# A change to a kernel

A Trainium2 kernel in Tile. Each change is traced through the code before it is run; then its result is given, and at the end why.

## The inputs

From the reference program:

~~~python
D_MODEL = 1024
BATCH = 1
SEQ = 1024
DEPTH = 1
N_MEM = 256
EPS = 1e-6
SSD_D_INNER = D_MODEL
SSD_HEAD_DIM = 64
SSD_HEADS = SSD_D_INNER // SSD_HEAD_DIM
SSD_GROUPS = 4
SSD_HEADS_PER_GROUP = SSD_HEADS // SSD_GROUPS
SSD_STATE = 128
SSD_CONV = 4
SSD_CHUNK = 128
SSD_CONV_DIM = SSD_D_INNER + 2 * SSD_GROUPS * SSD_STATE
DIL_PAIRS = ((128, 1), (512, 4), (2048, 16))
DIL_HEADS_PER_GROUP = 4
DIL_HEAD_DIM = 64
DIL_HEADS = len(DIL_PAIRS) * DIL_HEADS_PER_GROUP
DIL_WIDTH = DIL_HEADS * DIL_HEAD_DIM
DIL_OUT_WIDTH = DIL_HEADS_PER_GROUP * DIL_HEAD_DIM
MEM_HEADS = 4
MEM_HEAD_DIM = 192
MEM_WIDTH = MEM_HEADS * MEM_HEAD_DIM
ROPE_THETA = 500000.0
ROPE_FRACTION = 4
PEER_HEADS = 8
PEER_N_KEYS = 128
PEER_EXPERTS = PEER_N_KEYS * PEER_N_KEYS
PEER_QUERY_DIM = 256
PEER_TOPK = 16
PEER_BLOCK = 64
N_BRANCHES = 3
OFF_Z = 0
OFF_XBC = OFF_Z + SSD_D_INNER
OFF_DT = OFF_XBC + SSD_CONV_DIM
OFF_DQ = OFF_DT + SSD_HEADS
OFF_DK = OFF_DQ + DIL_WIDTH
F32 = jnp.float32
~~~

The reference program's inputs, by name, type and shape:

~~~text
x: float32 [1, 1024, 1024]
mem: float32 [1, 256, 1024]
positions: int32 [1, 1024]
norm_mix_w: float32 [1, 1024]
w_in: float32 [1, 1024, 9232]
ssd_conv_w: float32 [1, 4, 2048]
ssd_conv_b: float32 [1, 2048]
ssd_dt_bias: float32 [1, 16]
ssd_a_log: float32 [1, 16]
ssd_d: float32 [1, 16]
ssd_norm_w: float32 [1, 1024]
dil_q_norm_w: float32 [1, 64]
dil_k_norm_w: float32 [1, 64]
mem_norm_w: float32 [1, 1024]
w_mem_kv: float32 [1, 1024, 1536]
mem_q_norm_w: float32 [1, 192]
mem_k_norm_w: float32 [1, 192]
w_ssd_br: float32 [1, 1024, 1024]
w_dil_br: float32 [1, 256, 1024]
w_mem_br: float32 [1, 768, 1024]
w_out: float32 [1, 1024, 1024]
norm_ffn_w: float32 [1, 1024]
peer_w_query: float32 [1, 1024, 2048]
peer_sub_keys: float32 [1, 8, 2, 128, 128]
peer_down: float32 [1, 16384, 1024]
peer_up: float32 [1, 16384, 1024]
~~~

## The kernel

This version passes the check below. Parts that the changes do not touch are left out, as marked.

~~~python
import math
from contextlib import ExitStack
import numpy as np
import concourse.bass as bass
import concourse.tile as tile
from concourse import mybir
from concourse._compat import with_exitstack
F32 = mybir.dt.float32
F32R = mybir.dt.float32r
I32 = mybir.dt.int32
U32 = mybir.dt.uint32
AF = mybir.ActivationFunctionType
ALU = mybir.AluOpType
AX = mybir.AxisListType
P = 128
D = 1024
S = 1024
HB = 512
NT = 4
NMEM = 256
EPS = 1e-6
OFF_Z = 0
OFF_XBC = 1024
OFF_DT = 3072
OFF_DQ = 3088
OFF_DK = OFF_DQ + 768
OFF_DV = OFF_DK + 768
OFF_MQ = OFF_DV + 768
OFF_GATE = OFF_MQ + 768
TOPK = 16
PAIRS = [(a, min(TOPK, TOPK // (a + 1))) for a in range(TOPK)]
NCAND = sum(n for _, n in PAIRS)
NEG = -1e30
SLAB = 528
C_ID, C_LE, C_GT, C_MCUR, C_MPREV, C_M3C, C_M3P, C_Q2 = 0, 128, 256, 384, 512, 640, 768, 896
C_SEL, C_INV = 1408, 1432
N_CST = 1440
K_ID, K_IOTA, N_KEEP = 0, 128, 256
V_MIX, V_FFN, V_MEM, V_SSD, V_CW, V_CB, V_D = 0, 8, 16, 24, 32, 96, 112
N_VEC = 120
R_DTB, R_ALOG, R_DQ, R_DK, R_MQ, R_MK = 0, 16, 32, 96, 160, 352
N_ROW = 544
# ... lines 43 to 65 left out
GATHERED = [0, 1, 4, 5]
DENSE = [2, 3, 6, 7]
ND = len(DENSE)
LAG = 10
NDS = 20
GROUP = 4
WT = 16
PACE = 1.55
@with_exitstack
def tile_hybrid_block(ctx: ExitStack, tc: tile.TileContext, keep_d, cst_d, vec_d, row_d, pos_d, xT_d, memT_d, w_in, w_mem_kv,
                      w_ssd_br, w_dil_br, w_mem_br, w_out, w_query, subk_d, down_d, up_d, downT_d, out, taps=None):
    nc = tc.nc
    count = [0]
    pe_us = [0.0]
    def pool(name, stack=ctx, space=None, side="left"):
        kw = {"space": space} if space else {"side": side, "reuse_waits": "tile"}
        return stack.enter_context(tc.tile_pool(name=name, bufs=1, **kw))
    fixed = pool("fixed")
# ... lines 84 to 91 left out
    early_stack = front_stack.enter_context(ExitStack())
    ffix = pool("ffix", front_stack, side="right")
    fsmall = pool("fsmall", front_stack, side="right")
    slabs = pool("slabs", front_stack, side="right")
    early = [pool("early", early_stack, space=bass.MemoryType.PSUM)]
    def new(pl, shape, dt, tag, bufs):
        count[0] += 1
        return pl.tile(shape, dt, tag=tag, name=f"{tag}_{count[0]}", bufs=bufs)
    NSL = 32
    def slab(dt=F32, width=512):
        return new(slabs, [P, SLAB], dt, "slab", NSL)[:, :width]
    def uslab(dt=F32, width=512):
        return new(upool, [P, 512], dt, "uslab", 16)[:, :width]
    def tiny(n, dt=F32, tag="tiny", bufs=24):
        return new(small, [P, 64], dt, tag, bufs)[:, :n]
    def tiny2(n, dt=F32, tag="tiny2", bufs=6):
        return new(fsmall if tag in ("tiny2", "dt") else small, [P, 128 if tag == "tiny2" else n], dt, tag, bufs)[:, :n]
    def gtiny(n, dt, tag, bufs):
        return new(gsmall, [P, n], dt, tag, bufs)[:, :n]
    def big_ps():
        return new(psum, [P, 512], F32, "mm", 4)
    def ps():
        count[0] += 1
        if early and count[0] % 2:
            return new(early[0], [P, 512], F32, "e", 2)
        return new(psum, [P, 512], F32, "s", 2)
    def cost(ap, rate):
        n = 1
        for x in ap.shape[1:]:
            n *= x
        pe_us[0] += rate * max(n, 64) / 2400.0
    def mm(o, lhsT, rhs, **kw):
        cost(o, 4 if rhs.dtype == F32 else 1)
        nc.tensor.matmul(o, lhsT, rhs, **kw)
    def tr(o, x, i):
        cost(o, 2)
        nc.tensor.transpose(o, x, i)
    def tap(name, index, ap):
        if taps and name in taps:
            nc.sync.dma_start(taps[name][index], ap)
    keep = fixed.tile([P, N_KEEP], F32, name="keep")
    nc.sync.dma_start(keep, keep_d)
    vec = fixed.tile([P, N_VEC], F32, name="vec")
# ... lines 135 to 137 left out
    cst = ffix.tile([P, N_CST], F32, name="cst")
    nc.sync.dma_start(cst, cst_d)
    row = ffix.tile([P, N_ROW], F32, name="row")
    nc.sync.dma_start(row, row_d.partition_broadcast(P))
    pos_i = ffix.tile([P, 8], I32, name="pos_i")
# ... lines 143 to 145 left out
    ones = ffix.tile([P, P], F32, name="ones")
    nc.gpsimd.memset(ones, 1.0)
    last_w = [None]
    def after_weights():
        return tc.issue_after(last_w[0].ins) if last_w[0] is not None else ExitStack()
    def par(*jobs):
        alive = {i: 0.0 for i in range(len(jobs))}
        got = [None] * len(jobs)
        while alive:
            i = min(alive, key=alive.get)
            try:
                next(jobs[i][0])
                alive[i] += 1.0 / jobs[i][1]
                yield
            except StopIteration as e:
                got[i] = e.value
                del alive[i]
        return got
    def some(gen, n):
        for _ in range(n):
            if next(gen, "end") == "end":
                return
            yield
    def chain(*gens):
        got = []
        for g in gens:
            got.append((yield from g))
        return got
    def rsqrt(src, n, mul, add):
# ... lines 175 to 181 left out
        for _ in range(3):
# ... lines 183 to 186 left out
    def split(src, hi, lo):
        nc.scalar.copy(hi, src)
        nc.vector.tensor_tensor(out=lo, in0=src, in1=hi.bitcast(F32), op=ALU.subtract)
    def rms_bcast(chunks, ntile, inv_n, eps):
        w = ntile * P
        ss = ps()
        for k, c in enumerate(chunks):
            s = slab(width=w)
            nc.scalar.activation(out=s, in_=c, func=AF.Square)
            for i in range(ntile):
                mm(ss[:, i:i + 1], s[:, i * P:(i + 1) * P], ones[:, 0:1], start=k == 0 and i == 0, stop=k == len(chunks) - 1,
                   skip_group_check=True)
        r = rsqrt(ss[:, 0:ntile], ntile, inv_n, eps)
        b = ps()
        for i in range(ntile):
            mm(b[:, i * P:(i + 1) * P], r[:, i:i + 1].to_broadcast([P, P]), ident, start=True, stop=True)
        return b[:, 0:w]
    def weight_block(w, cols, k0, nk):
        width = sum(n for _, n in cols)
        def block(dt, tag, bufs):
            return new(wpool, [P, 512], dt, tag, bufs)[:, 0:nk * width].rearrange("p (k c) -> p k c", k=nk)
        raw = block(F32, "wraw", 4)
        at = 0
# ... lines 210 to 216 left out
    def mm_feat(w, cols, nk, act, evac):
        width = sum(n for _, n in cols)
        step = 512 // width
        nout = width // P
        acc = [big_ps() for _ in range(nout)]
        for k0 in range(0, nk, step):
            hi, lo = weight_block(w, cols, k0, step)
# ... lines 224 to 234 left out
    def mm_tok(w, cols, nk, act, pick, ntile, evac):
        width = sum(n for _, n in cols)
        step = 512 // width
        acc = [big_ps() for _ in range(ntile)]
        for k0 in range(0, nk, step):
            hi, lo = weight_block(w, cols, k0, step)
# ... lines 241 to 251 left out
    def natural(ap, i):
        return ap[:, i * P:(i + 1) * P]
    def by4(ap, i):
        return ap[:, i:HB:4]
    picks = [natural, by4, by4]
    cos16 = ffix.tile([P, 8, 16], F32, name="cos16")
    sin16 = ffix.tile([P, 8, 16], F32, name="sin16")
# ... lines 259 to 275 left out
    PI = 3.1415925
    for src, dst, at in ((quarter, cos16, 0), (ang, sin16, 8)):
# ... lines 278 to 281 left out
    cw = ffix.tile([P, 80], F32, name="cw")
    nc.vector.tensor_scalar(out=cw, in0=vec[:, V_CW:V_CW + 80], scalar1=0.5, scalar2=None, op0=ALU.mult)
    a_neg = ffix.tile([P, 16], F32, name="a_neg")
    nc.scalar.activation(out=a_neg, in_=row[:, R_ALOG:R_ALOG + 16], func=AF.Exp)
    nc.vector.tensor_scalar(out=a_neg, in0=a_neg, scalar1=-1.0, scalar2=None, op0=ALU.mult)
    mqk = ffix.tile([P, 192], F32, name="mqk")
    nc.vector.tensor_tensor(out=mqk, in0=row[:, R_MQ:R_MQ + 192], in1=row[:, R_MK:R_MK + 192], op=ALU.mult)
    halo = ffix.tile([P, 16, 3], F32, name="halo")
    state = ffix.tile([P, 4, 256], F32, name="state")
    nc.gpsimd.memset(halo, 0.0)
    nc.gpsimd.memset(state, 0.0)
    def norm_u(src_d, t0, width, vcol):
        xs = []
        for k in range(8):
            x = slab(width=width)
            with after_weights():
                nc.sync.dma_start(x, src_d[k * P:(k + 1) * P, t0:t0 + width])
            xs.append(x)
        b = rms_bcast(xs, width // P, 1.0 / D, EPS)
        for k in range(8):
            nc.vector.scalar_tensor_tensor(xs[k], xs[k], vec[:, vcol + k:vcol + k + 1], b, op0=ALU.mult, op1=ALU.mult)
        return xs
    def split_u(xs):
        u = []
        for x in xs:
            hi, lo = uslab(F32R), uslab(F32R)
            split(x, hi, lo)
            u.append((hi, lo))
        return u
    y_park = dram.tile([2, 16, P, HB], F32, name="y_park")
    Y_AT = [0, 8, 10]
    Y_N = [8, 2, 6]
    W_BR = [w_ssd_br, w_dil_br, w_mem_br]
    def park_y(hf, b, k, y):
        nc.sync.dma_start(y_park[hf, Y_AT[b] + k], y)
    def gated(hf, u, q, b, merged):
        gate = [None] * 4
        def take_gate(c, p):
            gate[c] = slab()
            nc.scalar.activation(out=gate[c], in_=p, func=AF.Tanh, scale=0.5)
        def take_branch(c, p):
            if merged[4 * q + c] is None:
                merged[4 * q + c] = gate[c]
                nc.vector.scalar_tensor_tensor(gate[c], gate[c], 1.0, p, op0=ALU.add, op1=ALU.mult)
            else:
                nc.vector.scalar_tensor_tensor(gate[c], gate[c], 1.0, p, op0=ALU.add, op1=ALU.mult)
                m = merged[4 * q + c]
                nc.gpsimd.tensor_tensor(out=m, in0=m, in1=gate[c], op=ALU.add)
        yield from mm_feat(w_in, [(OFF_GATE + b * D + q * 512, 512)], 8, u, take_gate)
        yield from mm_feat(W_BR[b], [(q * 512, 512)], Y_N[b], Splitter(Y_N[b], lambda k: y_park[hf, Y_AT[b] + k]), take_branch)
    class Splitter:
        def __init__(self, n, chunk, loads=True):
            self.n, self.chunk, self.loads = n, chunk, loads
            self.raw, self.done = {}, {}
        def fetch(self, k):
            if k < self.n and k not in self.raw:
                self.raw[k] = slab()
                with after_weights():
                    nc.sync.dma_start(self.raw[k], self.chunk(k))
        def __getitem__(self, k):
            if k not in self.done:
                if self.loads:
                    self.fetch(k)
                    self.fetch(k + 1)
                hi, lo = slab(F32R), slab(F32R)
                split(self.raw.pop(k) if self.loads else self.chunk(k), hi, lo)
                self.raw[k] = None
                self.done = {k: (hi, lo)}
            return self.done[k]
    def ssd_dt(hf, u):
        raw = new(wpool, [P, 128], F32, "wdt", 1)
        raw3 = raw.rearrange("p (k c) -> p k c", k=8)
        last_w[0] = nc.sync.dma_start(raw3, w_in[:, OFF_DT:OFF_DT + 16].rearrange("(k p) c -> p k c", p=P))
        dhi = new(wpool, [P, 128], F32R, "wdth", 1)
        dlo = new(wpool, [P, 128], F32R, "wdtl", 1)
        split(raw, dhi, dlo)
        dps = ps()
        for i in range(NT):
            for k in range(8):
# ... lines 361 to 388 left out
        nc.vector.tensor_tensor(out=da.rearrange("p (i h) -> p i h", h=16), in0=dt.rearrange("p (i h) -> p i h", h=16),
                                in1=a_neg.unsqueeze(1).to_broadcast([P, NT, 16]), op=ALU.mult)
        cps = ps()
        mm(cps[:, 0:64], gt, da, start=True, stop=True)
        mm(cps[:, 64:128], ones, da, start=True, stop=True)
        dec = new(fsmall, [P, 128], F32, "dec", 2)
        nc.scalar.activation(out=dec, in_=cps[:, 0:128], func=AF.Exp)
        tap("dt", (hf,), dt)
        yield
        return dt, da, dec
    def ssd_proj(hf, u, g):
        xbc = [None] * 4
        fid = [2 * g, 2 * g + 1, 8 + g, 12 + g]
        def take_xbc(c, pst):
# ... lines 403 to 417 left out
            nc.vector.scalar_tensor_tensor(acc, t, 1.0, acc, op0=ALU.add, op1=ALU.mult)
            tap("xbc", (slice(f * P, (f + 1) * P), slice(hf * HB, hf * HB + HB)), acc)
        yield from mm_feat(w_in, [(OFF_XBC + 256 * g, 256), (OFF_XBC + 1024 + 128 * g, 128), (OFF_XBC + 1536 + 128 * g, 128)], 8, u, take_xbc)
        sz = [None] * 2
        def take_z(c, pst):
            sz[c] = slab()
            nc.scalar.activation(out=sz[c], in_=pst, func=AF.Tanh, scale=0.5)
            nc.vector.scalar_tensor_tensor(sz[c], sz[c], 1.0, pst, op0=ALU.add, op1=ALU.mult)
        yield from mm_feat(w_in, [(OFF_Z + 256 * g, 256)], 8, u, take_z)
        return xbc, sz
    def ssd_scan(hf, g, dts, proj):
        (dt, da, dec), (xbc, sz) = dts, proj
        y = [slab(), slab()]
        bT, cT = xbc[2], xbc[3]
        for c in range(NT):
            cols = slice(c * P, (c + 1) * P)
            hs = slice(c * 16 + 4 * g, c * 16 + 4 * g + 4)
            tp = ps()
            tr(tp[:, 0:128], xbc[0][:, cols], ident)
            tr(tp[:, 128:256], xbc[1][:, cols], ident)
# ... lines 438 to 441 left out
            nc.vector.tensor_tensor(out=xd[:, 256:512].rearrange("p (h d) -> p h d", h=4), in0=xd[:, 0:256].rearrange("p (h d) -> p h d", h=4),
                                    in1=dec[:, hs].unsqueeze(2).to_broadcast([P, 4, 64]), op=ALU.mult)
            btok = new(fsmall, [P, 256], F32, "btok", 2)
            nc.scalar.copy(btok[:, 0:128], tp[:, 256:384])
            G = slab()
            G3 = G.rearrange("p (h s) -> p h s", h=4)
            nc.gpsimd.tensor_tensor(out=G3, in0=le.unsqueeze(1).to_broadcast([P, 4, P]),
                                    in1=da[:, hs].unsqueeze(2).to_broadcast([P, 4, P]), op=ALU.mult)
            sg = ps()
            mm(sg, gt, G, start=True, stop=True)
            L = slab()
            nc.scalar.activation(out=L, in_=sg, func=AF.Exp)
            ac = ps()
            mm(ac, ones, G, start=True, stop=True)
            nc.scalar.activation(out=G, in_=ac, func=AF.Exp)
            cb = ps()
            mm(cb[:, 0:128], bT[:, cols], cT[:, cols], start=True, stop=True)
            nc.vector.tensor_tensor(out=btok[:, 128:256], in0=cb[:, 0:128], in1=le, op=ALU.mult)
            L3 = L.rearrange("p (h s) -> p h s", h=4)
            nc.vector.tensor_tensor(out=L3, in0=L3, in1=btok[:, 128:256].unsqueeze(1).to_broadcast([P, 4, P]), op=ALU.mult)
            nc.gpsimd.tensor_tensor(out=G3, in0=G3, in1=cT[:, cols].unsqueeze(1).to_broadcast([P, 4, P]), op=ALU.mult)
            yp = ps()
            for h in range(4):
                o = yp[64 * (h % 2):64 * (h % 2) + 64, (h // 2) * P:(h // 2 + 1) * P]
                mm(o, xd[:, h * 64:(h + 1) * 64], L3[:, h, :], start=True, stop=False, skip_group_check=True)
                mm(o, state[:, g, h * 64:(h + 1) * 64], G3[:, h, :], start=False, stop=True, skip_group_check=True)
            for q in range(2):
                nc.vector.scalar_tensor_tensor(y[q][:, cols], xbc[q][:, cols], vec[:, V_D + 2 * g + q:V_D + 2 * g + q + 1],
                                               yp[:, q * P:(q + 1) * P], op0=ALU.mult, op1=ALU.add)
            sp = ps()
            mm(sp[:, 0:256], btok[:, 0:128], xd[:, 256:512], start=True, stop=True)
            st3 = state[:, g, :].rearrange("p (h d) -> p h d", h=4)
# ... lines 474 to 480 left out
        for q in range(2):
            nc.vector.scalar_tensor_tensor(y[q], y[q], vec[:, V_SSD + 2 * g + q:V_SSD + 2 * g + q + 1], b, op0=ALU.mult, op1=ALU.mult)
            tap("yssd", (slice((2 * g + q) * P, (2 * g + q + 1) * P), slice(hf * HB, hf * HB + HB)), y[q])
            park_y(hf, 0, 2 * g + q, y[q])
    kv = {}
    kv_park = dram.tile([3, P, 4, 512], F32, name="kv_park")
    def dil_project(hf, u, g):
        qk = [None] * NT
        ss = tiny(32)
        def take_qk(i, pst):
            qk[i] = slab()
            nc.scalar.copy(qk[i], pst)
            sq = slab()
            nc.scalar.activation(out=sq, in_=pst, func=AF.Square)
            nc.vector.tensor_reduce(out=ss[:, i * 8:(i + 1) * 8], in_=sq.rearrange("p (h d) -> p h d", d=64), axis=AX.X, op=ALU.add)
# ... lines 496 to 511 left out
        def take_v(i, pst):
            nc.scalar.copy(vs[i // 2][:, (i % 2) * 256:(i % 2) * 256 + 256], pst)
        yield from mm_tok(w_in, [(OFF_DV + 256 * g, 256)], 8, u, picks[g], NT, take_v)
        qkT = []
        for ch in range(4):
            tp = ps()
            for i in range(NT):
                tr(tp[:, i * P:(i + 1) * P], qk[i][:, ch * P:(ch + 1) * P], ident)
            dst = slab()
            nc.scalar.copy(dst, tp)
            qkT.append(dst)
            yield
        for i in range(NT):
# ... lines 525 to 534 left out
    def kv_load(g):
        ts = []
        for n in range(4 if g else 1):
            t = slab()
            with after_weights():
                nc.sync.dma_start(t, kv_park[g, :, n, :])
            ts.append(t)
        if g == 0:
            kv[0, 0, "last"] = ([ts[0][:, 0:128], ts[0][:, 128:256]], ts[0][:, 256:512])
        else:
            for i in range(NT):
                kv[0, g, i] = ([picks[g](k, i) for k in ts[0:2]], ts[2 + i // 2][:, (i % 2) * 256:(i % 2) * 256 + 256])
    def unit(hf, g, i, qT, st):
        blocks = [kv[hf, g, i]]
        if g == 0:
            if i > 0:
                blocks.append(kv[hf, g, i - 1])
            elif hf > 0:
                blocks.append(kv[0, 0, "last"])
        elif hf > 0:
            blocks.append(kv[hf - 1, g, i])
        nb = len(blocks)
        nk = nb * P
        mask = cst[:, (C_M3C if g == 2 else C_MCUR):][:, 0:nk]
        pr = [slab(), slab()]
        nm = tiny(4)
        for hp in range(2):
            sp = ps()
            rows = slice(64 * hp, 64 * hp + 64)
            for hh in range(2):
                for n, (kT, _) in enumerate(blocks):
# ... lines 566 to 572 left out
        for hp in range(2):
            for hh in range(2):
                h = 2 * hh + hp
                x = pr[hp][:, hh * 256:hh * 256 + nk]
                nc.scalar.activation(out=x, in_=x, func=AF.Exp, scale=0.125, bias=nm[:, h:h + 1], accum_out=st[:, 260 + h:261 + h])
            tp = ps()
            for hh in range(2):
                for n in range(nb):
# ... lines 581 to 583 left out
            nc.vector.tensor_copy(dst[:, 0:2 * nk], tp[:, 0:2 * nk])
            pT.append(dst)
        op = ps()
        for h in range(4):
            for n, (_, v) in enumerate(blocks):
# ... lines 589 to 605 left out
    def states():
        two = [slab(width=528), slab(width=528)]
        return [two[i // 2][:, (i % 2) * 264:(i % 2) * 264 + 264] for i in range(NT)]
    def dil_units(hf, g, qT, other):
        if hf:
            kv_load(g)
        st = states()
        for i in range(NT):
            unit(hf, g, i, qT, st[i])
            if other:
                join(other[i], st[i])
            yield
        return other or st
    def dil_order(st1):
        nat = states()
        for n in range(NT):
            pp = ps()
            for r in range(4):
                mm(pp[:, 0:264], cst[32 * n:32 * n + 32, C_Q2 + r * P:C_Q2 + (r + 1) * P], st1[r][32 * n:32 * n + 32, :],
                   start=r == 0, stop=r == 3, tile_position=(32 * n, 0))
            nc.scalar.copy(nat[n], pp[:, 0:264])
        return nat
    def dil_close(hf, qT, nat):
# ... lines 629 to 631 left out
        for n in range(NT):
# ... lines 633 to 638 left out
            nc.vector.tensor_tensor(out=a3, in0=a3, in1=m.unsqueeze(2).to_broadcast([P, 4, 64]), op=ALU.mult)
            tap("ydil", (slice(hf * HB + n * P, hf * HB + (n + 1) * P),), a[:, 0:256])
            tp = ps()
            for ch in range(2):
                tr(tp[:, ch * P:(ch + 1) * P], a[:, ch * P:(ch + 1) * P], ident)
# ... lines 644 to 648 left out
    mem_park = dram.tile([2, 3, P, 512], F32, name="mem_park")
    def mem_prepare():
        mn = []
        for x in norm_u(memT_d, 0, NMEM, V_MEM):
            both = slab(F32R)
            split(x, both[:, 0:256], both[:, 256:512])
            mn.append((both[:, 0:256], both[:, 256:512]))
        yield
        for j in range(2):
            s = [slab() for _ in range(3)]
            mk = [slab() for _ in range(2)]
            def take_v(i, pst):
                nc.scalar.copy(s[1][:, 256:512] if i == 0 else s[2][:, 0:256], pst[:, 0:256])
                nc.scalar.copy(s[2][:, 256 + i * P:256 + (i + 1) * P], pst[:, 256:384])
            def take_k(i, pst):
                nc.scalar.copy(mk[i][:, 0:384], pst)
            yield from mm_tok(w_mem_kv, [(768 + 384 * j, 384)], 8, mn, natural, 2, take_v)
            yield from mm_tok(w_mem_kv, [(384 * j, 384)], 8, mn, natural, 2, take_k)
            ss = tiny(4)
            for i in range(2):
                sq = slab(width=384)
                nc.scalar.activation(out=sq, in_=mk[i][:, 0:384], func=AF.Square)
                nc.vector.tensor_reduce(out=ss[:, 2 * i:2 * i + 2], in_=sq.rearrange("p (h d) -> p h d", d=192), axis=AX.X, op=ALU.add)
            r = rsqrt(ss, 4, 1.0 / 192, EPS)
            for i in range(2):
                for hd in range(2):
                    t = mk[i][:, hd * 192:(hd + 1) * 192]
                    nc.vector.scalar_tensor_tensor(t, t, r[:, 2 * i + hd:2 * i + hd + 1], mqk, op0=ALU.mult, op1=ALU.mult)
            for n in range(3):
                tp = ps()
                for i in range(2):
                    tr(tp[:, i * P:(i + 1) * P], mk[i][:, n * P:(n + 1) * P], ident)
                nc.scalar.copy(s[n // 2][:, (n % 2) * 256:(n % 2) * 256 + 256], tp[:, 0:256])
            for n in range(3):
                nc.sync.dma_start(mem_park[j, n], s[n])
            yield
    PIECES = [[(0, 0, 128, 0), (1, 0, 64, 128)], [(2, 0, 128, 256), (1, 64, 64, 192)]]
    def mem_proj(hf, u, j):
        s = []
        for n in range(3):
            t = slab()
            with after_weights():
                nc.sync.dma_start(t, mem_park[j, n])
            s.append(t)
        kT = [s[0][:, 0:256], s[0][:, 256:512], s[1][:, 0:256]]
        mv = [(s[1][:, 256:512], s[2][:, 256:384]), (s[2][:, 0:256], s[2][:, 384:512])]
        qm = [None] * 3
        ss = ps()
        def take(c, pst):
            qm[c] = slab()
            nc.scalar.copy(qm[c], pst)
            sq = slab()
            nc.scalar.activation(out=sq, in_=qm[c], func=AF.Square)
            for i in range(NT):
                at = C_SEL + 4 * (3 * j + c) + 2 * j
                mm(ss[:, i * 2:(i + 1) * 2], sq[:, i * P:(i + 1) * P], cst[:, at:at + 2],
                   start=c == 0 and i == 0, stop=c == 2, skip_group_check=True)
# ... lines 706 to 708 left out
    def mem_units(hf, j, proj):
        qm, rs, kT, mv = proj
        y = [slab() for _ in range(3)]
        for i0 in (0, 2):
            pr = [slab(), slab()]
            mx, l = tiny(4), tiny(4)
            for hd in range(2):
                sp = ps()
                for i in range(2):
                    for n, (ch, r0, nr, _) in enumerate(PIECES[hd]):
# ... lines 719 to 733 left out
            for hd in range(2):
                tp = ps()
                for i in range(2):
                    for mb in range(2):
# ... lines 738 to 741 left out
                nc.vector.tensor_copy(t, tp)
                pT.append(t)
            yield
            op = [ps(), ps()]
            for hd in range(2):
                for ch, r0, nr, f0 in PIECES[hd]:
# ... lines 748 to 754 left out
        for ch in range(3):
            tap("ymem", (slice((3 * j + ch) * P, (3 * j + ch + 1) * P), slice(hf * HB, hf * HB + HB)), y[ch])
            park_y(hf, 2, 3 * j + ch, y[ch])
    h_park = dram.tile([S, D], F32, name="h_park")
    hn_park = dram.tile([S, D], F32, name="hn_park")
    hnT_park = dram.tile([8, P, 256], F32, name="hnT_park")
    def close(hf, merged):
        t0 = hf * HB
        h = [None] * 8
        for q in range(2):
            def take(c, pst):
                k = 4 * q + c
                h[k] = slab()
                with after_weights():
                    nc.sync.dma_start(h[k], xT_d[k * P:(k + 1) * P, t0:t0 + HB])
                nc.vector.scalar_tensor_tensor(h[k], pst, 0.5, h[k], op0=ALU.mult, op1=ALU.add)
                tap("h", (slice(k * P, (k + 1) * P), slice(t0, t0 + HB)), h[k])
            yield from mm_feat(w_out, [(q * 512, 512)], 8, Splitter(8, lambda k: merged[k], False), take)
        def park(chunks, dst, tiles):
            for i in tiles:
                for q in range(2):
                    tp = ps()
                    for c in range(4):
                        tr(tp[:, c * P:(c + 1) * P], chunks[4 * q + c][:, i * P:(i + 1) * P], ident)
                    s = slab()
                    nc.scalar.copy(s, tp)
                    nc.sync.dma_start(dst[t0 + i * P:t0 + (i + 1) * P, q * 512:(q + 1) * 512], s)
                yield
        b = rms_bcast(h, NT, 1.0 / D, EPS)
        hn = []
        hs = []
        for k in range(8):
            s = slab()
            nc.vector.scalar_tensor_tensor(s, h[k], vec[:, V_FFN + k:V_FFN + k + 1], b, op0=ALU.mult, op1=ALU.mult)
            hi, lo = uslab(F32R), uslab(F32R)
            split(s, hi, lo)
            hn.append((hi, lo))
            hs.append(s)
        if hf == 0:
            for k in range(8):
                nc.sync.dma_start(hnT_park[k], hs[k][:, 256:512])
        yield from park(hs, hn_park, [i for i in range(NT) if hf * NT + i in GATHERED])
        yield from park(h, h_park, range(NT))
        return hn
    def top16(x, v, ix):
        nc.vector.max(out=v[:, 0:8], in_=x)
        nc.vector.max_index(out=ix[:, 0:8], in_max=v[:, 0:8], in_values=x)
        nc.vector.match_replace(out=x, in_to_replace=v[:, 0:8], in_values=x, imm_value=-3e38)
        nc.vector.max(out=v[:, 8:16], in_=x)
        nc.vector.max_index(out=ix[:, 8:16], in_max=v[:, 8:16], in_values=x)
    def two_heads(qd, sc, expert, top):
        vals, idxs, idf = tiny2(64, tag="vals", bufs=3), tiny2(64, U32, tag="idxs", bufs=3), tiny2(64, tag="idf", bufs=3)
        for c in range(4):
# ... lines 808 to 814 left out
        at = 0
        runs = [(a, n) for a, n in PAIRS if n > 1]
        for a, n in runs:
# ... lines 818 to 820 left out
            at += n
        a = len(runs)
        n = TOPK - a
        nc.vector.tensor_tensor(out=c3[:, :, at:at + n], in0=v4[:, :, 0, a:16], in1=v4[:, :, 1, 0:1].to_broadcast([P, 2, n]), op=ALU.add)
# ... lines 825 to 829 left out
        for h in range(2):
            top16(c3[:, h, :], top[:, o + h * 16:o + (h + 1) * 16], pos[:, h * 16:(h + 1) * 16])
        nc.vector.tensor_copy(posf, pos)
        junk = tiny2(NCAND, tag="junk", bufs=1)
        for j in range(32):
            nc.vector.scalar_tensor_tensor(junk, iota[:, 0:NCAND], posf[:, j:j + 1], d3[:, j // 16, :], op0=ALU.is_equal, op1=ALU.mult,
                                           accum_out=expert[:, o + j:o + j + 1])
    sc_park = dram.tile([8, 4, P, 512], F32, name="sc_park")
    def route(hf, hn, now, aside):
        found = {i: (gtiny(P, F32, "expert", 4), tiny2(P, tag="top", bufs=4)) for i in now}
        def project(qd):
            qT = [None] * 4
            def take(c, pst):
                qT[c] = slab()
                nc.scalar.copy(qT[c], pst)
            sk = slab()
            with after_weights():
                nc.sync.dma_start(sk, subk_d[:, qd * 512:(qd + 1) * 512])
            yield from mm_feat(w_query, [(qd * 512, 512)], 8, hn, take)
            return qT, sk
        def scores(qd, got):
            qT, sk = got
            for i in list(now) + [i for i in range(NT) if i not in now]:
                sp = ps()
                for c in range(4):
                    mm(sp[:, c * P:(c + 1) * P], qT[c][:, i * P:(i + 1) * P], sk[:, c * P:(c + 1) * P], start=True, stop=True)
                sc = slab()
                nc.scalar.copy(sc, sp)
                if i in now:
                    two_heads(qd, sc, *found[i])
                else:
                    nc.sync.dma_start(sc_park[hf * NT + i, qd], sc)
                yield
        got = yield from project(0)
        for qd in range(4):
            if qd == 1:
                aside()
            if qd < 3:
                _, got = yield from par((scores(qd, got), NT), (project(qd + 1), 8))
            else:
                yield from scores(qd, got)
        return {hf * NT + i: (found[i][0], softmax_of(hf * NT + i, *found[i])) for i in now}
    def route_later(tt, alloc, done):
        expert, top = gtiny(P, F32, "expert", 4), tiny2(P, tag="top", bufs=4)
        for qd in range(4):
            sc = alloc()[:, 0:512]
            nc.sync.dma_start(sc, sc_park[tt, qd])
            two_heads(qd, sc, expert, top)
            yield
        done[tt] = (expert, softmax_of(tt, expert, top))
    def softmax_of(tt, expert, top):
        t3 = top.rearrange("p (h k) -> p h k", h=8)
        gate = gtiny(P, F32, "gate", 5)
        g3 = gate.rearrange("p (h k) -> p h k", h=8)
        nc.vector.tensor_tensor(out=g3, in0=t3, in1=t3[:, :, 0:1].to_broadcast([P, 8, 16]), op=ALU.subtract)
        nc.scalar.activation(out=gate, in_=gate, func=AF.Exp)
        s = tiny(8)
        nc.vector.tensor_reduce(out=s, in_=g3, axis=AX.X, op=ALU.add)
        nc.vector.reciprocal(s, s)
        nc.vector.tensor_tensor(out=g3, in0=g3, in1=s.unsqueeze(2).to_broadcast([P, 8, 16]), op=ALU.mult)
        tap("expert", (slice(tt * P, (tt + 1) * P),), expert)
        tap("gate", (slice(tt * P, (tt + 1) * P),), gate)
        return gate
    def slots_for_gather(expert, gate):
        ids = gtiny(2 * P, I32, "ids", 4)
        nc.vector.tensor_copy(ids[:, 0:128], expert)
        tp = ps()
        tr(tp[:, 0:128], expert, ident)
        nc.vector.tensor_copy(ids[:, 128:256], tp[:, 0:128])
        return ids, gate
    zpad = [rows4.tile([P, 8, 4, 32], F32, name=f"zpad{i}") for i in range(2)]
    for z in zpad:
        nc.gpsimd.memset(z, 0.0)
    def row4():
        return new(rows4, [P, D], F32, "row4", 6)
    def peer_tile(tt, ids, gate):
        tok = slice(tt * P, (tt + 1) * P)
        hn = row4()
        nc.sync.dma_start(hn, hn_park[tok, :])
        act = gtiny(P, F32, "act", 2)
        for j in range(128):
            r = row4()
            nc.gpsimd.indirect_dma_start(out=r, out_offset=None, in_=down_d,
                                         in_offset=bass.IndirectOffsetOnAxis(ap=ids[:, j:j + 1], axis=0))
            nc.vector.tensor_tensor_reduce(out=r, in0=r, in1=hn, scale=1.0, scalar=0.0, op0=ALU.mult, op1=ALU.add, accum_out=act[:, j:j + 1])
            yield
        coef = gtiny(P, F32, "coef", 2)
        nc.scalar.activation(out=coef, in_=act, func=AF.Gelu)
        nc.vector.tensor_tensor(out=coef, in0=coef, in1=gate, op=ALU.mult)
        tap("coef", (tok,), coef)
        tp = new(up_pool[0], [P, D], F32, "up", 1)
        tr(tp[:, 0:128], coef, ident)
        cT = gtiny(P, F32, "coefT", 2)
        nc.vector.tensor_copy(cT, tp[:, 0:128])
        c3 = cT.rearrange("p (q j) -> p q j", q=4)
        up = new(up_pool[0], [P, D], F32, "up", 1)
        for s in range(4):
            z = zpad[s % 2]
            zf = z.rearrange("p j q c -> p (j q c)")
            def diagonal(q, s):
                at = 32 * q + 8 * s
                return zf[:, at:at + 7 * 129 + 1:129]
            for q in range(4):
                nc.gpsimd.memset(diagonal(q, (s - 2) % 4), 0.0)
            for q in range(4):
                nc.vector.tensor_copy(diagonal(q, s), c3[:, q, 8 * s:8 * s + 8])
            for jj in range(8):
                for q in range(4):
                    t = 32 * q + 8 * s + jj
                    r = row4()
                    nc.gpsimd.indirect_dma_start(out=r, out_offset=None, in_=up_d,
                                                 in_offset=bass.IndirectOffsetOnAxis(ap=ids[:, 128 + t:129 + t], axis=0))
                    for hh in range(2):
                        nc.tensor.matmul(up[32 * q:32 * q + 32, hh * 512:(hh + 1) * 512], z[:, jj, q, :], r[:, hh * 512:(hh + 1) * 512],
                                         start=s == 0 and jj == 0, stop=s == 3 and jj == 7, tile_position=(0, 32 * q), skip_group_check=True)
                    pe_us[0] += 0.56
                    yield
        h = row4()
        nc.sync.dma_start(h, h_park[tok, :])
        nc.vector.tensor_tensor(out=h, in0=h, in1=up, op=ALU.add)
        nc.sync.dma_start(out[tok, :], h)
    NB = ND * P // WT
    w_park = dram.tile([NB, P, P, WT], F32, name="w_park")
    def gates_of(d, expert, gate, alloc):
        t, slots, ei = alloc(F32), alloc(F32), alloc(I32)[:, 0:P]
        nc.vector.tensor_copy(ei, expert)
        nc.vector.tensor_scalar(out=ei, in0=ei, scalar1=7, scalar2=None, op0=ALU.logical_shift_right)
        nc.vector.tensor_copy(t[:, 0:128], ei)
        nc.vector.scalar_tensor_tensor(t[:, 128:256], t[:, 0:128], -128.0, expert, op0=ALU.mult, op1=ALU.add)
        nc.scalar.copy(t[:, 256:384].bitcast(F32R), gate)
        nc.vector.tensor_tensor(out=t[:, 384:512], in0=gate, in1=t[:, 256:384], op=ALU.subtract)
        tp = ps()
        for n in range(4):
            tr(tp[:, n * P:(n + 1) * P], t[:, n * P:(n + 1) * P], ident)
        nc.scalar.copy(slots, tp)
        yield
        sl = slots.rearrange("p (n t) -> p n t", n=4)
        iota4 = iota.unsqueeze(1).to_broadcast([P, 4, P])
        for b in range(P // WT):
            stage = new(rows4, [P, P, WT], F32, "wst", 1)
            for t4 in range(WT // 4):
                t0 = b * WT + t4 * 4
                def of(n):
                    return sl[:, n, t0:t0 + 4].unsqueeze(2).to_broadcast([P, 4, P])
                o2, oh, ol = (alloc(F32R).rearrange("p (t c) -> p t c", t=4) for _ in range(3))
                nc.vector.tensor_tensor(out=o2, in0=iota4, in1=of(1), op=ALU.is_equal)
                nc.vector.tensor_tensor(out=oh, in0=iota4, in1=of(0), op=ALU.is_equal)
                nc.gpsimd.tensor_tensor(out=ol, in0=oh.bitcast(F32), in1=of(3), op=ALU.mult)
                pw = ps()
                for tq in range(4):
                    nc.scalar.activation(out=oh[:, tq, :], in_=oh[:, tq, :].bitcast(F32), func=AF.Copy, scale=sl[:, 2, t0 + tq:t0 + tq + 1])
                    o = pw[:, tq * P:(tq + 1) * P]
                    mm(o, o2[:, tq, :], oh[:, tq, :], start=True, stop=False)
                    mm(o, o2[:, tq, :], ol[:, tq, :], start=False, stop=True)
                nc.scalar.copy(stage[:, :, t4 * 4:t4 * 4 + 4], pw.rearrange("p (t c) -> p c t", t=4))
                yield
            nc.sync.dma_start(w_park[d * (P // WT) + b], stage)
    def dense(found, hn, dpool):
        NW = ND * P
        def dslab(dt=F32):
            return new(dpool, [P, NW], dt, "dslab", NDS)
        acc = []
        for n, tt in enumerate(DENSE):
            a = new(dpool, [P, D], F32, f"acc{n}", 1)
            with after_weights():
                nc.sync.dma_start(a, h_park[tt * P:(tt + 1) * P, :])
            acc.append(a)
        for k in range(8):
            x = dslab()[:, 0:256]
            with after_weights():
                nc.sync.dma_start(x, hnT_park[k])
            split(x, hn[k][0][:, 0:256], hn[k][1][:, 0:256])
        def hidden(c):
            p = ps()[:, 0:NW]
            for k0 in (0, 4):
                raw = new(wpool, [P, 512], F32, "wraw", 4)
                last_w[0] = nc.sync.dma_start(raw.rearrange("p (k e) -> p k e", k=4), downT_d[c][:, k0:k0 + 4, :])
                hi, lo = new(wpool, [P, 512], F32R, "whi", 3), new(wpool, [P, 512], F32R, "wlo", 3)
                split(raw, hi, lo)
                for k in range(4):
                    ah, al = hn[k0 + k]
                    h, l = natural(hi, k), natural(lo, k)
                    mm(p, h, ah, start=k0 + k == 0, stop=False)
                    mm(p, h, al, start=False, stop=False)
                    mm(p, l, ah, start=False, stop=k0 + k == 7)
            g = dslab()
            nc.scalar.activation(out=g, in_=p, func=AF.Gelu)
            return g
        ahead = {}
        def begin():
            for c in range(LAG):
                ahead[c] = hidden(c)
                yield
        def gates():
            for d, tt in enumerate(DENSE):
                if tt >= NT:
                    yield from gates_of(d, *found[tt], dslab)
        yield from par((gates(), 66), (begin(), LAG))
        sides.append([tail_b(dslab), pe_us[0]])
        wbig = [None]
        def product(c):
            g = ahead.pop(c)
            if c % 8 == 0:
                wbig[0] = new(dpool, [P, NB, 8, WT], F32, "wbig", 2)
                last_w[0] = nc.sync.dma_start(wbig[0], w_park[:, :, c:c + 8, :].rearrange("b p c t -> p b c t"))
            g3 = g.rearrange("p (b t) -> p b t", t=WT)
            nc.vector.tensor_tensor(out=g3, in0=g3, in1=wbig[0][:, :, c % 8, :], op=ALU.mult)
            hi, lo = dslab(F32R), dslab(F32R)
            split(g, hi, lo)
            return hi, lo
        for c0 in range(0, P, GROUP):
            coef = [None] * GROUP
            for dh in range(2):
                o = [big_ps() for _ in range(ND)]
                for j in range(GROUP):
                    c = c0 + j
                    if dh == 0:
                        if c + LAG < P:
                            ahead[c + LAG] = hidden(c + LAG)
                        coef[j] = product(c)
                    raw = new(wpool, [P, 512], F32, "wraw", 4)
                    last_w[0] = nc.sync.dma_start(raw, up_d[c * P:(c + 1) * P, dh * 512:(dh + 1) * 512])
                    hi = new(wpool, [P, 512], F32R, "whi", 3)
                    lo = new(wpool, [P, 512], F32R, "wlo", 3)
                    split(raw, hi, lo)
                    ch, cl = coef[j]
                    for n in range(ND):
                        mm(o[n], natural(ch, n), hi, start=j == 0, stop=False)
                        mm(o[n], natural(ch, n), lo, start=False, stop=False)
                        mm(o[n], natural(cl, n), hi, start=False, stop=j == GROUP - 1)
                    yield
                for n in range(ND):
                    a = acc[n][:, dh * 512:(dh + 1) * 512]
                    nc.vector.tensor_tensor(out=a, in0=a, in1=o[n], op=ALU.add)
        for n, tt in enumerate(DENSE):
            nc.sync.dma_start(out[tt * P:(tt + 1) * P, :], acc[n])
    def ssd(hf, u, last):
        dts, proj = yield from chain(ssd_dt(hf, u), ssd_proj(hf, u, 0))
        for g in range(4):
            beside = (ssd_proj(hf, u, g + 1), 12) if g < 3 else last
            _, proj = yield from par((ssd_scan(hf, g, dts, proj), 4), beside)
        return proj
    def attend(hf, u, mp):
        _, mp = yield from par((mem_units(hf, 0, mp), 6), (mem_proj(hf, u, 1), 8))
        _, q1 = yield from par((mem_units(hf, 1, mp), 6), (dil_project(hf, u, 1), 16))
        st, q2 = yield from par((dil_units(hf, 1, q1, None), 4), (dil_project(hf, u, 2), 16))
        _, q0 = yield from par((dil_units(hf, 2, q2, st), 4), (dil_project(hf, u, 0), 16))
        return q0, dil_order(st)
    def front(hf, u, before):
        merged = [None] * 8
        mp = (yield from ssd(hf, u, (chain(*before, mem_proj(hf, u, 0)), 8 + 34 * len(before))))[-1]
        q0, nat = yield from attend(hf, u, mp)
        yield from par((dil_close(hf, q0, nat), 4), (gated(hf, u, 0, 0, merged), 16))
        for q, b in ((0, 2), (0, 1), (1, 0), (1, 2), (1, 1)):
            yield from gated(hf, u, q, b, merged)
        kv.clear()
        return merged
    queue = []
    sides = []
    def tail_a():
        done = {}
        for tt in DENSE:
            if tt < NT:
                for _ in route_later(tt, slab, done):
                    yield 20.0
        for d, tt in enumerate(DENSE):
            if tt < NT:
                for _ in gates_of(d, *done[tt], slab):
                    yield 9.0
    def tail_b(dslab):
        done = {}
        for tt in GATHERED:
            if tt >= NT:
                for _ in route_later(tt, dslab, done):
                    yield 15.0
                queue.append((tt, *slots_for_gather(*done[tt])))
    def gathers():
        while True:
            if queue:
                for _ in peer_tile(*queue.pop(0)):
                    yield PACE
            else:
                yield 5.0
    def main():
        u = split_u(norm_u(xT_d, 0, HB, V_MIX))
        merged = yield from front(0, u, [mem_prepare()])
        del u
        hn = yield from close(0, merged)
        xs = []
        found = yield from route(0, hn, (0, 1), lambda: xs.extend(norm_u(xT_d, HB, HB, V_MIX)))
        del hn
        for tt, got in found.items():
            queue.append((tt, *slots_for_gather(*got)))
        early.clear()
        early_stack.close()
        up_pool.append(pool("up_pool", space=bass.MemoryType.PSUM))
        sides.append([tail_a(), pe_us[0]])
        sides.append([gathers(), pe_us[0]])
        u = split_u(xs)
        merged = yield from front(1, u, [])
        del u, xs
        hn = yield from close(1, merged)
        found = yield from route(1, hn, (2, 3), lambda: None)
        front_stack.close()
        yield from dense(found, hn, pool("dpool", side="right"))
    up_pool = []
    for _ in main():
        for side in list(sides):
            while side[1] <= pe_us[0]:
                step = next(side[0], None)
                if step is None:
                    sides.remove(side)
                    break
                side[1] += step
    while queue:
        for _ in peer_tile(*queue.pop(0)):
            pass
def _layout(inp):
    def f(a):
        return np.ascontiguousarray(a)
    def per(v, n):
        return np.asarray(v).reshape(n, P).T
    cst, keep = shape_constants()
    vec = np.concatenate(
        [per(inp["norm_mix_w"][0], 8), per(inp["norm_ffn_w"][0], 8), per(inp["mem_norm_w"][0], 8), per(inp["ssd_norm_w"][0], 8),
         np.asarray(inp["ssd_conv_w"][0]).reshape(4, 16, P).transpose(2, 1, 0).reshape(P, 64), per(inp["ssd_conv_b"][0], 16),
         per(np.repeat(np.asarray(inp["ssd_d"][0]), 64), 8)], axis=1)
    rows = np.concatenate([np.asarray(inp[n][0]) for n in
                           ("ssd_dt_bias", "ssd_a_log", "dil_q_norm_w", "dil_k_norm_w", "mem_q_norm_w", "mem_k_norm_w")])
    down = np.asarray(inp["peer_down"][0])
    return {
        "keep": keep, "cst": cst, "vec": f(vec), "rows": f(rows), "pos": f(np.asarray(inp["positions"])[0].reshape(8, P).T),
        "xT": f(np.asarray(inp["x"])[0].T), "memT": f(np.asarray(inp["mem"])[0].T), "w_in": f(inp["w_in"][0]),
        "w_mem_kv": f(inp["w_mem_kv"][0]), "w_ssd_br": f(inp["w_ssd_br"][0]), "w_dil_br": f(inp["w_dil_br"][0]),
        "w_mem_br": f(inp["w_mem_br"][0]), "w_out": f(inp["w_out"][0]), "w_query": f(inp["peer_w_query"][0]),
        "subk": f(np.asarray(inp["peer_sub_keys"])[0].reshape(16, P, P).transpose(2, 0, 1).reshape(P, 16 * P)),
        "down": f(down), "up": f(inp["peer_up"][0]),
        "downT": f(down.reshape(P, P, 8, P).transpose(0, 3, 2, 1)),
    }
def kernel(**inputs):
    import concourse.bacc as _bacc
    from concourse.bass_utils import run_bass_kernel_spmd as _run
    nc = _bacc.Bacc("TRN2", target_bir_lowering=False, num_devices=1)
    arrays, args = {}, []
    for name, a in _layout(inputs).items():
        arrays[f"in_{name}_dram"] = a
        args.append(nc.dram_tensor(f"in_{name}_dram", a.shape, mybir.dt.from_np(a.dtype), kind="ExternalInput").ap())
    args.append(nc.dram_tensor("out_0_dram", (S, D), F32, kind="ExternalOutput").ap())
    with tile.TileContext(nc) as tc:
        tile_hybrid_block(tc, *args)
    r = _run(nc, [arrays], core_ids=[0])
    return r.results[0]["out_0_dram"].reshape(1, S, D)
~~~

## The check

Each version is built for the chip and then run in the instruction-level simulator with its race detector on. The run must end, and the outputs must be finite and agree with the reference within bounds. A version can fail by a data race, a semaphore race, a deadlock, NaN or inf, wrong values, a read of memory that it has not written, or a refusal by the build. The simulator fills memory that was never written with NaN and refuses most reads of bytes that still belong to an earlier tile. Tile gives a tile its slot at its first write; tiles of one tag take their slots in the order in which the code first writes them, while other ready work may be reordered; a deadlock over slots is found when the kernel is built.

## Change 1, to the kernel above

~~~diff
--- before.py
+++ after.py
@@ -902,7 +902,7 @@
         nc.gpsimd.memset(z, 0.0)
     def row4():
         return new(rows4, [P, D], F32, "row4", 6)
-    def peer_tile(tt, ids, gate):
+    def dots(tt, ids, gate):
         tok = slice(tt * P, (tt + 1) * P)
         hn = row4()
         nc.sync.dma_start(hn, hn_park[tok, :])
@@ -917,10 +917,13 @@
         nc.scalar.activation(out=coef, in_=act, func=AF.Gelu)
         nc.vector.tensor_tensor(out=coef, in0=coef, in1=gate, op=ALU.mult)
         tap("coef", (tok,), coef)
-        tp = new(up_pool[0], [P, D], F32, "up", 1)
+        tp = ps()
         tr(tp[:, 0:128], coef, ident)
         cT = gtiny(P, F32, "coefT", 2)
         nc.vector.tensor_copy(cT, tp[:, 0:128])
+        ready.append((tt, ids, cT))
+    def ups(tt, ids, cT):
+        tok = slice(tt * P, (tt + 1) * P)
         c3 = cT.rearrange("p (q j) -> p q j", q=4)
         up = new(up_pool[0], [P, D], F32, "up", 1)
         for s in range(4):
@@ -950,7 +953,7 @@
         nc.sync.dma_start(out[tok, :], h)
     NB = ND * P // WT
     w_park = dram.tile([NB, P, P, WT], F32, name="w_park")
-    def gates_of(d, expert, gate, alloc):
+    def gates_of(d, expert, gate, alloc, ps=ps):
         t, slots, ei = alloc(F32), alloc(F32), alloc(I32)[:, 0:P]
         nc.vector.tensor_copy(ei, expert)
         nc.vector.tensor_scalar(out=ei, in0=ei, scalar1=7, scalar2=None, op0=ALU.logical_shift_right)
@@ -1023,8 +1026,9 @@
         def gates():
             for d, tt in enumerate(DENSE):
                 if tt >= NT:
-                    yield from gates_of(d, *found[tt], dslab)
+                    yield from gates_of(d, *found[tt], dslab, big_ps)
         yield from par((gates(), 66), (begin(), LAG))
+        paces.update(dots=4.5, ups=4.5, route=15.0)
         sides.append([tail_b(dslab), pe_us[0]])
         wbig = [None]
         def product(c):
@@ -1084,32 +1088,33 @@
             yield from gated(hf, u, q, b, merged)
         kv.clear()
         return merged
-    queue = []
+    queue, ready = [], []
+    paces = {}
     sides = []
     def tail_a():
         done = {}
         for tt in DENSE:
             if tt < NT:
                 for _ in route_later(tt, slab, done):
-                    yield 20.0
+                    yield paces["route"]
         for d, tt in enumerate(DENSE):
             if tt < NT:
                 for _ in gates_of(d, *done[tt], slab):
-                    yield 9.0
+                    yield paces["gates"]
     def tail_b(dslab):
         done = {}
         for tt in GATHERED:
             if tt >= NT:
                 for _ in route_later(tt, dslab, done):
-                    yield 15.0
+                    yield paces["route"]
                 queue.append((tt, *slots_for_gather(*done[tt])))
-    def gathers():
+    def stream(todo, work, pace):
         while True:
-            if queue:
-                for _ in peer_tile(*queue.pop(0)):
-                    yield PACE
+            if todo:
+                for _ in work(*todo.pop(0)):
+                    yield paces[pace]
             else:
-                yield 5.0
+                yield 1.0
     def main():
         u = split_u(norm_u(xT_d, 0, HB, V_MIX))
         merged = yield from front(0, u, [mem_prepare()])
@@ -1123,8 +1128,10 @@
         early.clear()
         early_stack.close()
         up_pool.append(pool("up_pool", space=bass.MemoryType.PSUM))
+        paces.update(dots=4.0, ups=4.0, route=40.0, gates=7.0)
         sides.append([tail_a(), pe_us[0]])
-        sides.append([gathers(), pe_us[0]])
+        sides.append([stream(ready, ups, "ups"), pe_us[0]])
+        sides.append([stream(queue, dots, "dots"), pe_us[0]])
         u = split_u(xs)
         merged = yield from front(1, u, [])
         del u, xs
@@ -1141,9 +1148,11 @@
                     sides.remove(side)
                     break
                 side[1] += step
-    while queue:
-        for _ in peer_tile(*queue.pop(0)):
-            pass
+    while queue or ready:
+        for todo, work in ((ready, ups), (queue, dots)):
+            if todo:
+                for _ in work(*todo.pop(0)):
+                    pass
 def _layout(inp):
     def f(a):
         return np.ascontiguousarray(a)
~~~

### Trace

1. The hunks in order.
- `peer_tile` becomes `dots`: row4 tiles `hn` and `r`, tags "act", "coef".
- The transpose target moves from tag "up" (1 slot) to `ps()`. `dots` ends with `ready.append((tt, ids, cT))`. `ups` takes the rest: "up", `zpad`, row4 `r` and `h`, the store to `out`.
- `gates_of` gains the parameter `ps=ps`.
- In `dense`, `gates_of` receives `big_ps` (tag "mm", 4 slots), and the paces become dots 4.5, ups 4.5, route 15.
- New list `ready`, dict `paces`, generator `stream`; idle step 1.0.
- `main` sets paces dots 4.0, ups 4.0, route 40, gates 7, and starts two streams.
- The final loop drains `ready` and `queue`.

2. PSUM moves. After `early.clear()`, `ps()` gives tag "s" with 2 slots. In `dots`, `tp` is written by `tr` and read by `tensor_copy(cT, tp[:, 0:128])` with no yield between, so it is held briefly. In `gates_of` with `big_ps`, the [P, 512] shape is the same; `tp` and `pw` are each evacuated by `nc.scalar.copy` before the next yield. `begin()` uses "s", so "mm" is free at that point. No pool grows. Closed.

3. Hand-over of names. `cT` is written before `ready.append`, and `ups` reads it only after popping. "coefT" has 2 slots: at equal paces `ups(0)` runs beside `dots(1)`, so at most two are live. "ids" has 4 slots for four gathered tiles. Every `paces` key is set before the sides first run. These close.

4. row4 under two streams. Tag "row4" has 6 slots. `hn` is held through all 128 trips of `dots`. Each `r` is written by one indirect DMA and released by readers traced in the same step (the reduce, or two matmuls). One long-lived tile plus short ones fits in 6. `h` is taken at the end of `ups` and released by its store. No slot cycle is visible in the printed lines.

5. Does every gathered tile get traced to its end? The stream generators are infinite. They advance only inside `for _ in main():` while `side[1] <= pe_us[0]`. When `main()` ends, a generator suspended inside `work(*todo.pop(0))` is never resumed, and its tile is already out of the list. The final loop only handles entries still in `queue` or `ready`. A tile cut mid-`ups` never reaches `nc.sync.dma_start(out[tok, :], h)`. The timing has to be counted.

6. Work needed. `dots` yields 128 times. `ups` yields 4·8·4 = 128 times and adds `pe_us[0] += 0.56` each, 71.7 per tile. Tiles 0 and 1 are queued before the streams start at T0. At pace 4.0: `dots(0)` spans T0 to T0+512, `dots(1)` to T0+1024, `ups(0)` T0+512 to T0+1024, `ups(1)` to T0+1536. In the passing code a tile took 256 · 1.55 = 397, so two tiles took 794.

7. Time from T0 to `tail_b`. The matmul lines of `mm_feat` and `mm_tok` are left out; the estimate assumes the three-product pattern printed in `hidden`, at 512/2400 = 0.213 per matmul.
- A 512-column, 8-chunk projection: 4·8·3 = 96 matmuls, about 20.5.
- `front(1)`: in-projections of 6144 columns, about 246; gates of 3072 columns, 123; branches 41; scan and attention roughly 150 to 200.
- `close` about 65, `route` about 95, `tail_a` about 30.
- In `dense`: `begin` 10·24·0.213 = 51; `gates` 2·32·8·(128/2400) = 27.
- `ups` additions up to 140.
The sum is about 950 to 1050. So T1, where `tail_b` starts, is near T0+1000. `dots(1)` ends about then, and `ups(1)` has most of its trips left, now at pace 4.5.

8. Time in the dense loop. Per chunk c: `hidden` 24 matmuls = 5.12 (for 118 chunks, 604), and 2·4·3 = 24 up matmuls = 5.12 (128 chunks, 655). The total is 1259. The side additions are at most three `ups` tiles, 215, plus under a microsecond of transposes. The end of `main` lies at most at T1+1475.

9. Tiles 4 and 5 against that budget. `tail_b` yields four times at 15: tile 4 is queued at T1+60, tile 5 at T1+120.
- `dots(4)`: 128·4.5 = 576, from T1+60 at the earliest to T1+636.
- `dots(5)`: to T1+1212.
- `ups(4)`: T1+636 to T1+1212.
- `ups(5)`: popped at T1+1212, needs until T1+1788.
An idle stream keeps `side[1]` level with `pe_us[0]` by steps of 1.0, so no credit is banked. The end comes at about T1+1259 plus `ups(1)` remainder (up to 72), `ups(4)` (72) and part of `ups(5)`, near T1+1420. That is after T1+1212, so tile 5 is popped from `ready`, and before T1+1788, so only about 45 of its 128 trips are traced. If `dots(1)` ends later than T1+60, everything shifts later; tile 5 escapes only if the shift puts the end in a gap between pops, and then tile 4's `ups`, which runs up to that same moment, would be cut instead. If `front` is longer than estimated, `ups(1)` adds less and the end is near T1+1345, still inside the window. The count rests on printed lines.

10. Constant check. In the passing code tiles 4 and 5 need 60 + 794 = 854 against 1259 plus additions, which fits. The old code passes for that reason, and the new paces need 1788.

11. Consequence. Both lists are empty at the end, so the final loop does nothing. Rows 640 to 767 of `out` are never written: `DENSE` stores cover tiles 2, 3, 6, 7 only. The abandoned `up` tile has matmul writes, an accumulation with no `stop` matmul and no reader; its matmuls carry `skip_group_check=True`, which lowers the chance of a refusal. No later tile asks for the "up" slot, so no slot deadlock follows. No instruction reads the unwritten rows, so no refused read occurs. Never-written memory holds NaN, and the output is compared whole.

12. Weighing. The cut of `ups(5)` follows from the printed paces on every schedule, since it happens at trace time. A builder complaint about the unfinished tile or a slot deadlock from unseen lines is possible but not shown. The forecast is that the run ends and 128 output rows come back as NaN.

Verdict before the run: it produces NaN or inf (chance of passing: 6 in 100).

### Result

The version produced NaN or inf.

~~~text
output 0 (1, 1024, 1024): relative error nan (under 2e-2 is asked for); farthest at (0, 640, 0): nan for 1.12202787399292; 131072 of 1048576 elements are not finite
~~~

## Trying a fix

Steps 5, 9 and 11 found it. The element (0, 640, 0) is the first of tile 5, and 131072 is its 128 rows times 1024. The repair here keeps a started tile listed and resumes its suspended generator after `main()`, which the final loop cannot do.

~~~diff
--- before.py
+++ after.py
@@ -1112,6 +1112,7 @@
         while True:
             if todo:
-                for _ in work(*todo.pop(0)):
+                for _ in work(*todo[0]):
                     yield paces[pace]
+                todo.pop(0)
             else:
                 yield 1.0
@@ -1150,8 +1151,6 @@
                 side[1] += step
     while queue or ready:
-        for todo, work in ((ready, ups), (queue, dots)):
-            if todo:
-                for _ in work(*todo.pop(0)):
-                    pass
+        for side in sides:
+            next(side[0], None)
 def _layout(inp):
     def f(a):
~~~

A tile now leaves its list only once its generator ends, so the final loop resumes the cut `ups` until its store to `out`; `dots` appends to `ready` before its own pop, so neither hand-over is lost. No buffer is added and the streams interleave as before. The remaining risks are a slot deadlock in the newly traced trips, with 6 "row4" slots, and a wrong value elsewhere that the NaN hid. Both look small. Chance of passing: 90 in 100.

The patched version passed the check.

The run confirms that resuming both streams until the lists are empty completes the output within bounds, without deadlock; the patched version was not run on a chip. The patch cures the fault and gives up neither the split into streams nor an overlap. The two edits were tested only together. A `tail_b` suspended while both lists are empty would still be dropped; by step 9 it ends early in the dense loop.

## Why change 1 failed

A generator that another loop drives must either finish the work it has begun before that loop ends or be resumed after it; an idle stream may be dropped. This rule comes from the code: an instruction enters the program only when its line is traced.

The earlier kernel had the same kind of closing loop. What protected it was the margin in step 10: at `PACE = 1.55` both late tiles ended inside the dense loop.

A chip would be harmed too: the failing program holds no store for those rows.

The trace in hindsight. Steps 5, 8 and 9 decided it: the suspended generator and 1788 against at most 1475.

Step 7 has two false figures under its own three-product assumption. "branches 41": `Y_N` sums to 16, so 2 · 4 · 16 · 3 = 384 matmuls give about 82. "`close` about 65": 41 for `w_out`, 5 for 48 transposes and 4 for `rms_bcast` give about 50. Together they move T1 later by about 26; in step 9 that changes only how much of `dots(1)` and `ups(1)` is left at T1, and the verdict stands.

Step 7 rested on the left-out lines of `mm_feat` and `mm_tok`, and "about 45" trips in step 9 is an estimate. The result settles steps 11 and 12: the build accepted the unfinished `up` tile, no slot deadlock arose, and only tile 5 came back non-finite. The pass of the patched version shows that the NaN hid no second fault the check can see.

To carry over. When a change alters the paces or the staging of generators that pop work from a list and are driven by another loop, count whether each popped item finishes before that loop ends. Where one may not, check that the final drain resumes the suspended generators and does not only empty the lists.
